# A change to a kernel

A Trainium2 kernel in raw Bass for eight cores. Each change is traced through the code before it is run; then its result is given, and at the end why.

## The inputs

From the reference program:

~~~python
D_MODEL = 1024
BATCH = 16
SEQ = 256
DEPTH = 2
DEC_BATCH = 8
DEC_SEQ = 1024
PAST_LEN = 256
GRID_W = 64
POOL_WINDOWS = (2, 4, 8, 16)
N_POOL_GROUPS = len(POOL_WINDOWS)
POOL_WIDTH = D_MODEL // 4
POOL_GROUP = POOL_WIDTH // N_POOL_GROUPS
ATTN_WIDTH = D_MODEL // 2
N_HEADS = 4
V_DIM = ATTN_WIDTH // N_HEADS
QK_DIM = V_DIM // 2
Q_BLOCK = 128
ROPE_BASE = 10000.0
ROPE_AXIS_DIM = QK_DIM // 2
CHUNK = 128
SGU_WIDTH = D_MODEL // 4
SGU_GROUPS = 4
SGU_GROUP_DIM = SGU_WIDTH // SGU_GROUPS
QK_WIDTH = N_HEADS * 2 * QK_DIM
IN_WIDTH = POOL_WIDTH + 2 * QK_WIDTH + ATTN_WIDTH + 2 * SGU_WIDTH
MIX_WIDTH = POOL_WIDTH + ATTN_WIDTH + SGU_WIDTH
SPLITS = (POOL_WIDTH, POOL_WIDTH + QK_WIDTH, POOL_WIDTH + 2 * QK_WIDTH,
          POOL_WIDTH + 2 * QK_WIDTH + ATTN_WIDTH)
D_FF = -(-8 * D_MODEL // (3 * 256)) * 256
N_MOD = 6
EPS = 1e-6
def setup_inputs(seed: int = 0) -> dict:
    key = jax.random.key(seed)
    ks = jax.random.split(key, 32)
    f32 = jnp.float32
    nrm = lambda k, shape, s: (jax.random.normal(k, shape, f32) * s)
    gain = lambda k, shape: 1.0 + 0.02 * jax.random.normal(k, shape, f32)
    return {
        "x_prompt": nrm(ks[0], (BATCH, SEQ, D_MODEL), 1.0),
        "x_sample": nrm(ks[1], (DEC_BATCH, DEC_SEQ, D_MODEL), 1.0),
        "cache_k": nrm(ks[2], (DEC_BATCH, DEPTH, PAST_LEN, N_HEADS, 2 * QK_DIM), 1.0),
        "cache_v": nrm(ks[3], (DEC_BATCH, DEPTH, PAST_LEN, N_HEADS, V_DIM), 1.0),
        "c": nrm(ks[4], (DEC_BATCH, D_MODEL), 1.0),
        "c_ctx": nrm(ks[5], (D_MODEL,), 1.0),
        "norm1_g": gain(ks[6], (DEPTH, D_MODEL)),
        "w_ada": nrm(ks[7], (DEPTH, D_MODEL, N_MOD * D_MODEL), 0.5 * D_MODEL ** -0.5),
        "b_ada": nrm(ks[8], (DEPTH, N_MOD * D_MODEL), 0.02),
        "w_in": nrm(ks[9], (DEPTH, D_MODEL, IN_WIDTH), D_MODEL ** -0.5),
        "w_pool": nrm(ks[10], (DEPTH, N_POOL_GROUPS, POOL_GROUP, POOL_GROUP), POOL_GROUP ** -0.5),
        "pool_scale": gain(ks[11], (DEPTH, POOL_WIDTH)),
        "lam_q1": nrm(ks[12], (DEPTH, QK_DIM), 0.1),
        "lam_k1": nrm(ks[13], (DEPTH, QK_DIM), 0.1),
        "lam_q2": nrm(ks[14], (DEPTH, QK_DIM), 0.1),
        "lam_k2": nrm(ks[15], (DEPTH, QK_DIM), 0.1),
        "subln_g": gain(ks[16], (DEPTH, V_DIM)),
        "sgu_norm_g": gain(ks[17], (DEPTH, SGU_WIDTH)),
        "w_sgu": nrm(ks[18], (DEPTH, SGU_GROUPS, CHUNK, CHUNK), CHUNK ** -0.5),
        "b_sgu": nrm(ks[19], (DEPTH, SGU_GROUPS, CHUNK), 0.02),
        "w_out": nrm(ks[20], (DEPTH, MIX_WIDTH, D_MODEL), MIX_WIDTH ** -0.5),
        "norm2_g": gain(ks[21], (DEPTH, D_MODEL)),
        "w_ffn_in": nrm(ks[22], (DEPTH, D_MODEL, 2 * D_FF), D_MODEL ** -0.5),
        "w_ffn_out": nrm(ks[23], (DEPTH, D_FF, D_MODEL), D_FF ** -0.5),
        "final_g": gain(ks[24], (D_MODEL,)),
    }
~~~

## The kernel

This version passes the check below. Parts that the changes do not touch are left out, as marked.

~~~python
import math
import numpy as np
import concourse.bass as bass
import concourse.mybir as mybir
from concourse.bass_utils import run_bass_kernel_spmd
F32 = mybir.dt.float32
BF16 = mybir.dt.bfloat16
AF = mybir.ActivationFunctionType
ALU = mybir.AluOpType
AX = mybir.AxisListType
D = 1024
NTOK = 1536
NT = 3
# ... lines 14 to 17 left out
PADW = 1584
# ... lines 19 to 31 left out
        self.seen = {}
    def up(self, key):
        self.n += self.step
        self.seen[key] = self.n
        return self.sem, self.step
    def at(self, key):
        return self.sem, (1 if self.plan is None else self.plan[key])
    def now(self):
        return self.sem, self.n
class Psum:
# ... lines 42 to 51 left out
    def take(self, key, *banks):
        assert key not in self.bank_of, key
        before = []
# ... lines 55 to 61 left out
        return [self.emptied(o) for o in before]
# ... lines 63 to 74 left out
    def emptied(self, key):
        return self.emptysem[self.bank_of[key]], (1 if self.plan is None else self.plan[key])
# ... lines 77 to 84 left out
def build(plan):
# ... lines 86 to 90 left out
    xin = din("xin", [NT, 2, 128, 4 * 512])
# ... lines 92 to 116 left out
    X = sb("X", [128, NT, 8, 512], F32)
# ... lines 118 to 143 left out
    STG = sb("STG", [128, 2, 1024], F32)
# ... lines 145 to 157 left out
    A_SH = 47328
    ARENA_BYTES = max(A_SH + 4 * PADW * 4, NFF * NTOK * 2)
# ... lines 160 to 169 left out
    PP = aview(A_SH, 2 * PADW * 4, F32).rearrange("p (j n) -> p j n", j=2)
    PA = aview(A_SH + 2 * PADW * 4, PADW * 4, F32)
    PB = aview(A_SH + 3 * PADW * 4, PADW * 4, F32)
    VN = aview(A_QT + 6144, 6144, BF16).rearrange("p (c n) -> p c n", c=12)
    EB = aview(A_SH + 8192, 12288, BF16).rearrange("p (i n) -> p i n", i=12)
    GROW = aview(A_SH + 4 * PADW * 4 - 512, 512, F32)
# ... lines 176 to 181 left out
    psum = Psum(nc, plan)
    counts = {}
    def count(name, step=1):
        counts[name] = Count(nc, name, plan, step)
        return counts[name]
# ... lines 187 to 206 left out
    pad_zero = count("pad_zero")
# ... lines 208 to 217 left out
    act_nb = count("act_nb")
    pool_ss = count("pool_ss")
    pool_rz = count("pool_rz")
    pe_sq = count("pe_sq")
    pe_pv = count("pe_pv")
    pe_nb = count("pe_nb")
    pe_piece = count("pe_piece")
    dve_lam = count("dve_lam")
    dve_mod = count("dve_mod")
    dve_xr = count("dve_xr")
    dve_rope = count("dve_rope")
    pool_qk = count("pool_qk")
    pool_sq = count("pool_sq")
    dve_pool = count("dve_pool")
    dve_nb = count("dve_nb")
# ... lines 233 to 238 stand in the diff
    within = lambda lo, hi: (min(lo // 512, 2), slice(lo - min(lo // 512, 2) * 512, hi - min(lo // 512, 2) * 512))
    def xs(m, lo, hi):
        t, cs = within(lo, hi)
        return X[:, t, m, cs]
    cond_of = (0, 1, 1)
    kcol_of_tile = (1280, 256, 768)
    def modap(l, i, k, c):
        return MOD[:, l, i * 8 + k, c:c + 1]
    FO_PARTS = ((0, 8), (8, 8), (16, 6))
    pieces = []
    def piece(key, src, nk=8):
        pieces.append((key, src, nk))
    W_IN_ORDER = (8, 0, 5, 6, 7, 3, 1, 4, 2)
    for j in range(4):
        piece(("ada", 0, j), w_ada[0, j])
    for l in range(2):
# ... lines 255 to 258 left out
            piece(("ada", l, j), w_ada[l, j])
        for pc in range(4):
            piece(("out", l, pc), w_out[l, pc])
        for jp in range(11):
            piece(("gate", l, jp), w_fi[l, jp])
            piece(("up", l, jp), w_fi[l, 11 + jp])
        for pc in range(4):
            for part, (kb, nk) in enumerate(FO_PARTS):
                piece(("fo", l, pc, part), w_fo[l, pc, :, kb * PIECE:(kb + nk) * PIECE], nk)
    ADA1_AT = {6: 0, 14: 2, 22: 4, 30: 6}
    ADA_MM = dict(zip((3, 13, 25, 37, 49, 61, 70, 80), range(8, 24, 2)))
    ADA_TURN = dict(zip((5, 17, 29, 41, 53, 63, 72, 82), range(8, 24, 2)))
    POOLED_AT = dict(zip((0, 2, 4, 7, 8, 18), [(j, t) for j in range(2) for t in range(NT)]))
    slot_of = {key: i % RING_SLOTS for i, (key, _, _) in enumerate(pieces)}
    piece_end = {}
    def ring(key):
# ... lines 275 to 281 stand in the diff
    def stat_bank(tag, t):
        return 5 if tag == ("n1", 0) or (tag == ("n1", 1) and t > 0) else (6, 7, 5)[t]
    def ada_home(j):
        off = (A_KT, A_KT + 4096, A_KT + 8192, A_QT + 8192)[j - 4]
        return aview(off, 4096, BF16)
    W7 = aview(A_QT, 4096, BF16).rearrange("p (k n) -> p k n", k=8)
    def ada1_home(j):
        i = j % 4
        if i < 2:
            return STG[:, i, :].bitcast(BF16)
        return POOLED[:].rearrange("p j n -> p (j n)")[:, 0:2048] if i == 2 else aview(NFF * NTOK * 2, 4096, BF16)
    VTF = aview(A_VT, 8192, F32).rearrange("p (i n) -> p i n", i=4)
    PAF = aview(A_SH + 2 * PADW * 4, 12288, F32).rearrange("p (i n) -> p i n", i=6)
    def normed_slot(l, w, t, k):
        if (l, w, t) == (0, 1, 0):
            return k
        if (l, w, t) == (0, 1, 1):
            return 4 + k % 4
        if (l, w, t) in ((0, 1, 2), (1, 1, 1), (1, 1, 2)):
            return 8 + k if k < 6 else k - 6
        return k % (2 * w)
    def normed(l, w, t, k):
        b = normed_slot(l, w, t, k)
        return TMPF[:, b, :] if b < 4 else VTF[:, b - 4, :] if b < 8 else PAF[:, b - 8, :]
    ON_DVE = ((0, 1, 5, 0), (0, 1, 7, 0))
    def hy(l, w, k, t):
        return (dve_hy if (l, w, k, t) in ON_DVE else act_hy).at((l, w, k, t))
    def next_norm(l):
# ... lines 310 to 316 stand in the diff
    ROTATED = [(l, i, half, t) for l in range(2) for i in QK_ORDER for half in range(2) for t in (1, 2)]
    rope_no = {key: n for n, key in enumerate(ROTATED)}
    BOUND_PARTS = [("k", None, None)] + [(kind, hh, t) for kind in "kq" for hh in range(2) for t in range(NT)]
    def bound_columns(kind, hh, t):
        if hh is None:
            return (0, 2, 20, 22)
        first = {"k": (40 + 8 * hh, 20 * hh + 4, 20 * hh + 12), "q": (56 + 8 * hh, 72 + 16 * hh, 72 + 16 * hh + 8)}[kind][t]
        return tuple(first + 2 * b for b in range(4))
    UNITS = []
    UNIT_ORDER = ((0, 0), (0, 2), (0, 1), (1, 2), (1, 0), (2, 2), (1, 1), (3, 2), (2, 0), (2, 1), (3, 0), (3, 1))
    for i, (h, part) in enumerate(UNIT_ORDER):
        if part == 2:
            UNITS.append(dict(i=i, h=h, nb=(h // 2) * 4 + h % 2, nkc=2, y0=0, halves=[(0, 256, 0, 1280, [10, 11]), (256, 256, 256, 1536, [12, 13])]))
        else:
            UNITS.append(dict(i=i, h=h, nb=(h // 2) * 4 + 2 + h % 2, nkc=10, y0=512 + part * 512,
                              halves=[(0, 512, 512 + part * 512, 0, list(range(10)))]))
# ... lines 333 to 362 left out
    def pe_program(e):
        state = {"fb": 0, "set": 0, "sq": 0}
# ... lines 365 to 386 left out
        def ada_turn(l, j, bank):
# ... lines 388 to 390 left out
            e.wait_ge(*psum.emptied(("ada", l, j)))
# ... lines 392 to 394 left out
        def stat(tag, m, t):
# ... lines 396 to 400 left out
            if pairs and m % 2 == 0:
                state["sq"] += 1
# ... lines 403 to 407 left out
            ins = e.matmul(PS[:, stat_bank(tag, t), :], ONES[:], SQB[state["sq"] % 4], start=(m == pairs), stop=(m == 7))
            state["sq"] += 1
# ... lines 410 to 413 left out
        def stat_ffn(t, i):
            key = ("stat", ("n1", 1), t)
            for w in psum.take(key, stat_bank(("n1", 1), t)):
                e.wait_ge(*w)
            e.wait_ge(*dve_acc.at((("n1", 1), 6, t)))
            e.matmul(PS[:, stat_bank(("n1", 1), t), :], ONES[:], XB[:, t, :], start=True, stop=False)
            e.wait_ge(*act_sq.at((("n1", 1), t, 7)))
            e.matmul(PS[:, stat_bank(("n1", 1), t), :], ONES[:], SQB[(state["sq"] + i) % 4], start=False, stop=True
                     ).then_inc(*psum.fill(key))
        def stat_last(s, i):
            key = ("stat", NF, s)
            for w in psum.take(key, NF_BANK[s]):
                e.wait_ge(*w)
            lo, hi = STRETCH[s]
            n, t = hi - lo, stretch_tile(s)
            e.wait_ge(*dve_acc.at((NF, 6, s)))
            e.matmul(PS[:, NF_BANK[s], 0:n], ONES[:], XB[:, t, lo - t * 512:hi - t * 512], start=True, stop=False)
            e.wait_ge(*act_sq.at((NF, s, 7)))
            e.matmul(PS[:, NF_BANK[s], 0:n], ONES[:], SQB[(state["sq"] + i) % 4][:, 0:n], start=False, stop=True
                     ).then_inc(*psum.fill(key))
        def next_bank(n=5):
            state["fb"] += 1
            return state["fb"] % n
# ... lines 437 to 490 left out
        def sgv_gate(l, t):
            e.wait_ge(*dve_vn.at((l, t)))
            for j in range(2):
                bk = next_bank()
                key = ("gate", l, t, j)
# ... lines 496 to 504 left out
        def bound_sums(l, batch, p):
# ... lines 506 to 510 left out
            for b, col in enumerate(bound_columns(*BOUND_PARTS[p])):
                ins = e.matmul(PS[:, 5, col:col + 2], SQB[state["sq"] % 4][:, b * 128:(b + 1) * 128], HALF2[:], start=True, stop=True)
            state["sq"] += 1
# ... lines 514 to 546 left out
        def pv(l, g):
            U, kc = STEPS[g]
            h, last = U["h"], U["nkc"] - 1
            e.wait_ge(*psum.emptied(("s", l, g)))
# ... lines 551 to 573 left out
            for w in psum.take(key, 7):
                e.wait_ge(*w)
            e.wait_ge(*dve_o.at((l, i, "scaled")))
            for blk in range(4):
                ins = e.matmul(PS[:, 7, blk * 128:(blk + 1) * 128], OSB[:, i % 2, blk, :], IDB[:], start=True, stop=True)
            ins.then_inc(*psum.fill(key))
        e.wait_ge(*act_sct.at("sct"))
        e.wait_ge(*memset_done.at("ones"))
        for j in range(0, 8, 2):
            ada(0, j, 6 + j // 2 % 2)
            if j < 4:
                for m in range(2 * j, 2 * j + 4):
                    stat(("n1", 0), m, 0)
            ada_turn(0, j, 6 + j // 2 % 2)
        for l in range(2):
# ... lines 589 to 599 stand in the diff
                for cc in range(4):
                    v_mm(l, t * 4 + cc)
                    if l == 0 and t < 2 and cc == 1:
                        for m in (range(4), range(4, 8))[t]:
                            stat(("n1", 0), m, t + 1)
                if l == 0:
                    if t == 0:
                        for m in range(4, 8):
                            stat(("n1", 0), m, 1)
                    for j in range(2):
                        group(("u", 0, j, t), ("in", 0, 7), j * 128, t)
            if l == 1:
                for j in range(2):
                    for t in range(NT):
                        group(("u", 1, j, t), ("in", 1, 7), j * 128, t)
# ... lines 615 to 618 left out
            for i in QK_ORDER:
# ... lines 620 to 623 left out
                for half in range(2):
                    for t in range(NT):
                        key = ("p1", l, i, half, t)
# ... lines 627 to 669 left out
            e.wait_ge(*pool_sgu.at((l, 1, NT - 1)))
            for g, (m, t) in enumerate(WO):
# ... lines 672 to 677 left out
                for k in range(8):
# ... lines 679 to 681 left out
                    if m == 0 and k == 5:
                        e.wait_ge(*psum.emptied(("yb", l, LAST_UNIT[t])))
# ... lines 684 to 690 left out
            state["fb"] = 0
            for t in range(NT):
                for j in range(4):
                    for name in ("gate", "up"):
# ... lines 695 to 701 left out
                        for k in range(8):
                            if j == 0 and name == "gate":
# ... lines 704 to 710 left out
            for jp in range(2, 11):
                n = 0
                for jj in range(2):
                    j = jp * 2 + jj
                    for base, name in ((0, "gate"), (3, "up")):
# ... lines 716 to 718 left out
                        for t in range(NT):
                            for w in psum.take((name + "f", l, j, t), base + t):
                                e.wait_ge(*w)
                        for k in range(8):
                            for t in range(NT):
# ... lines 724 to 727 left out
                        piece_end[pk] = (name + "f", l, j, NT - 1)
# ... lines 729 to 735 left out
            assert state["sq"] == SQ_BEFORE[l]
            e.wait_ge(*psum.emptied(("upf", l, NFF - 2, NT - 1)))
            state["fb"] = 4 if l == 0 else 3
            for m in range(6):
                pc = m // 2
                banks = [next_bank(5 if l == 0 else 4) for t in range(NT)]
                for t in range(NT):
                    for w in psum.take(("fo", l, m, t), banks[t]):
                        e.wait_ge(*w)
                for part in range(2):
                    pk = ("fo", l, pc, part)
                    e.wait_ge(*ring_in[slot_of[pk]].at(pk))
                    for k in range(8):
                        kk = part * 8 + k
                        for t in range(NT):
# ... lines 751 to 756 left out
                if m == 0:
                    e.wait_ge(*psum.emptied(("upf", l, NFF - 1, NT - 1)))
                for t in range(NT):
# ... lines 760 to 763 left out
                piece_end[pk] = ("fo", l, m, NT - 1)
            if l == 0:
                for some in (FO_LAST[0:1], FO_LAST[1:2], FO_LAST[2:]):
# ... lines 767 to 770 left out
                    for part, (kb, nk) in enumerate(FO_PARTS):
# ... lines 772 to 782 left out
                        if len(some) > 1 and part == 0:
                            stat_ffn(0, 16)
        for s, (lo, hi) in enumerate(STRETCH):
            for m in (6, 7):
# ... lines 787 to 789 left out
                for part, (kb, nk) in enumerate(FO_PARTS):
                    pk = ("fo", 1, 3, part)
                    e.wait_ge(*ring_in[slot_of[pk]].at(pk))
                    for k in range(nk):
                        ins = e.matmul(PS[:, bk, 0:hi - lo], ring(pk)[:, k, m % 2 * 128:m % 2 * 128 + 128],
                                       ACTB[:, kb + k, lo:hi], start=(kb + k == 0), stop=(kb + k == NFF - 1))
# ... lines 796 to 799 left out
    def act_program(e):
        def wait_x(tag, t, k):
            if tag == ("n1", 0):
                e.wait_ge(*x_in[2 * t + k // 4].at((t, k // 4)))
            elif tag[0] == "n2":
                e.wait_ge(*psum.emptied(("wo", tag[1], k, t)))
            else:
                e.wait_ge(*psum.emptied(("fo", 0 if tag == ("n1", 1) else 1, k, t)))
        def square_read(user):
# ... lines 809 to 815 left out
            return dve_acc.at((tag, m, t)) if tag in (("n1", 1), NF) else pe_sq.at((tag, t, m))
        def sq(tag, m, t):
            wait_x(tag, t, m)
            if tag in (("n1", 1), NF) and m == 0:
# ... lines 820 to 825 left out
            lo, hi = STRETCH[t] if tag == NF and m >= 6 else (t * 512, t * 512 + 512)
            e.activation(out=SQB[n % 4][:, 0:hi - lo], in_=xs(m, lo, hi), func=AF.Square).then_inc(*act_sq.up((tag, t, m)))
        def root(tag, t):
# ... lines 829 to 831 left out
            e.wait_ge(*psum.emptied(("stat", tag, t)))
# ... lines 833 to 839 left out
        def ev_pool(l, j, t):
            key = ("p1", l, 0, j, t)
            bk = psum.bank(key)
            if t == 0:
                dst = PP[:, j, 8:552].rearrange("p (s w) -> p s w", w=272)[:, :, 0:256]
                src = PS[:, bk, :].rearrange("p (s w) -> p s w", w=256)
            else:
                dst = PP[:, j, 552 + (t - 1) * 512:552 + t * 512]
# ... lines 848 to 850 left out
        def ev_qk(l, i, half, t):
            key = ("p1", l, i, half, t)
            bk = psum.bank(key)
            e.wait_ge(*psum.full(key))
            if t == 0:
# ... lines 856 to 861 left out
                e.wait_ge(*psum.emptied(key))
# ... lines 863 to 871 left out
        def stage_out(b, key):
# ... lines 873 to 877 left out
            e.activation(out=STG[:, b, 0:512], in_=PS[:, psum.bank(key), :], func=AF.Copy).then_inc(*psum.empty(key))
# ... lines 879 to 890 left out
        def sgv_gelu(l, t):
            key = ("sgv", l, t)
            e.wait_ge(*psum.full(key))
            if t > 0:
                e.wait_ge(*dve_vn.at((l, t - 1)))
# ... lines 896 to 905 left out
        def exp(l, g):
            U, kc = STEPS[g]
            key = ("s", l, g)
            if kc == 0:
                e.wait_ge(*psum.emptied(("bb", l, U["h"] // 2)))
# ... lines 911 to 922 left out
        def silu(l, j, t):
# ... lines 924 to 926 left out
            if len(xb_ffn) >= 3:
                e.wait_ge(*psum.emptied(xb_ffn[-3]))
            xb_ffn.append(("upf", l, j, t))
            e.activation(out=XB[:, b, :], in_=PS[:, psum.bank(key), :], func=AF.Silu).then_inc(*psum.empty(key))
        def gained(m, s):
            lo, hi = STRETCH[s]
            e.activation(out=xs(m, lo, hi), in_=xs(m, lo, hi), func=AF.Copy, scale=SVT[:, 48 + m:49 + m]).then_inc(*act_gain.up((m, s)))
        def root_last(s):
            n = STRETCH[s][1] - STRETCH[s][0]
            e.wait_ge(*psum.full(("stat", NF, s)))
            e.activation(out=rstd(NF, s), in_=PS[:, NF_BANK[s], 0:n], func=AF.Ln, scale=1.0 / D,
                         bias=EPSB[:]).then_inc(*psum.empty(("stat", NF, s)))
            e.wait_ge(*psum.emptied(("stat", NF, s)))
            e.activation(out=rstd(NF, s), in_=rstd(NF, s), func=AF.Exp, scale=-0.5).then_inc(*act_rstd.up((NF, s)))
# ... lines 941 to 947 left out
        for m in range(8):
            sq(("n1", 0), m, 0)
        e.wait_ge(*memset_done.at("ones"))
        root(("n1", 0), 0)
        for half in range(2):
# ... lines 953 to 958 left out
        for m in range(4):
            sq(("n1", 0), m, 1)
        stage_out(0, ("v", 0, 0))
        stage_out(1, ("v", 0, 1))
        for m in range(4, 8):
            sq(("n1", 0), m, 1)
# ... lines 965 to 971 left out
        for m in range(4):
            sq(("n1", 0), m, 2)
# ... lines 974 to 976 left out
        for m in range(4, 8):
            sq(("n1", 0), m, 2)
# ... lines 979 to 991 left out
        for l in range(2):
            if l == 1:
# ... lines 994 to 996 left out
                for t in range(NT):
# ... lines 998 to 1011 left out
                for j in range(2):
                    for t in range(NT):
                        ev_u(1, j, t)
            for i in QK_ORDER:
# ... lines 1016 to 1018 left out
                for half in range(2):
                    for t in range(NT):
# ... lines 1021 to 1029 left out
            for g, (m, t) in enumerate(WO):
                sq(n2, m, t)
# ... lines 1032 to 1040 left out
            for t in range(NT):
# ... lines 1042 to 1045 left out
            for j in range(4, NFF):
                for t in range(NT):
                    silu(l, j, t)
            tag = next_norm(l)
            for m in range(6):
                for t in range(NT):
                    sq(tag, m, t)
            if l == 0:
                for (m, t) in FO_LAST[:2]:
                    sq(tag, m, t)
# ... lines 1056 to 1058 left out
                for (m, t) in FO_LAST[2:]:
                    sq(tag, m, t)
        for s in range(len(STRETCH)):
            for m in (6, 7):
                if s > 0 and m == 6:
                    root_last(s - 1)
                sq(NF, m, s)
# ... lines 1066 to 1069 left out
    def dve_program(e):
# ... lines 1071 to 1077 left out
        def ada(l, j):
# ... lines 1079 to 1081 left out
            e.tensor_tensor(out=MOD[:, l, a0:a0 + 4, :].rearrange("p (a i) c -> p a i c", a=2),
                            in0=PS[:, psum.bank(key), 0:8].rearrange("p (i a c) -> p a i c", i=2, a=2),
                            in1=SVT[:, 128 + 48 * l + a0:132 + 48 * l + a0].rearrange("p (a i) -> p a i", a=2).unsqueeze(3).to_broadcast([128, 2, 2, 2]),
                            op=ALU.add).then_inc(*psum.empty(key))
            for (name, AA, goff, moff, first) in (("A1", A1, 16, 8, 4), ("A2", A2, 32, 32, 16)):
                if j in (first, first + 2):
                    n = (j - first) // 2
                    ks = slice(4 * n, 4 * n + 4)
                    e.wait_ge(*psum.emptied(key))
                    e.scalar_tensor_tensor(out=AA[:, l, ks, :], in0=MOD[:, l, moff + 4 * n:moff + 4 * n + 4, :], scalar=1.0,
                                           in1=SVT[:, goff + 8 * l + 4 * n:goff + 8 * l + 4 * n + 4].unsqueeze(2).to_broadcast([128, 4, 2]),
                                           op0=ALU.add, op1=ALU.mult).then_inc(*dve_mod.up((l, name, n)))
# ... lines 1094 to 1103 left out
        def affine(l, w, AA, shi, t, ks):
# ... lines 1105 to 1107 left out
            for k in ks:
                e.tensor_scalar(out=HY[:, k, tile(t)], in0=normed(l, w, t, k), scalar1=AA[:, l, k, c:c + 1],
                                scalar2=modap(l, shi, k, c), op0=ALU.mult, op1=ALU.add).then_inc(*dve_hy.up((l, w, k, t)))
        def gained(m, t):
            lo, hi = t * 512, t * 512 + 512
            e.wait_ge(*act_sq.at((NF, t, m)))
            e.tensor_scalar(out=xs(m, lo, hi), in0=xs(m, lo, hi), scalar1=SVT[:, 48 + m:49 + m], scalar2=None,
                            op0=ALU.mult).then_inc(*dve_acc.up(("gained", m, t)))
        def scaled(s, halves=(0, 1)):
            lo, hi = STRETCH[s]
            e.wait_ge(*act_rstd.at((NF, s)))
            e.wait_ge(*dve_acc.at(("gained", 5, stretch_tile(s))))
            e.wait_ge(*act_gain.at((7, s)))
            for half in halves:
                ks = slice(4 * half, 4 * half + 4)
                e.tensor_tensor(out=xs(ks, lo, hi), in0=xs(ks, lo, hi), in1=rstd(NF, s).unsqueeze(1).to_broadcast([128, 4, hi - lo]),
                                op=ALU.mult).then_inc(*dve_y.up((s, half)))
        def ev_qk(l, i, half, t):
            key = ("p1", l, i, half, t)
# ... lines 1127 to 1136 left out
        def shift_add(dst, src, lo, hi, sh_a, sh_b, p0=0, p1=128):
            e.tensor_tensor(out=dst[p0:p1, lo:hi], in0=src[p0:p1, lo + sh_a:hi + sh_a],
                            in1=src[p0:p1, lo + sh_b:hi + sh_b], op=ALU.add).then_inc(*dve_rope.up("shift"))
            e.wait_ge(*dve_rope.now())
        def pool_finish(l, j, half, src):
            p0, p1 = 64 * half, 64 * half + 64
            PJ = PP[p0:p1, j, :]
            seqs = lambda a, o, n: a[:, 8:552].rearrange("p (s w) -> p s w", w=272)[:, :, o:o + n]
            src = src[p0:p1]
            ends = ((src[:, 8:8 + 3 * 272].rearrange("p (s w) -> p s w", w=272)[:, :, 0:8], 0, 3),
                    (seqs(src, 248, 8), 8, 2), (src[:, 1568:1576].unsqueeze(1), 8, 1))
            for (a, ea, n) in ends:
                e.tensor_tensor(out=a, in0=a, in1=EDGE[p0:p1, j, ea:ea + 8].unsqueeze(1).to_broadcast([64, n, 8]),
                                op=ALU.mult).then_inc(*dve_rope.up("edge"))
            e.wait_ge(*dve_rope.now())
            e.scalar_tensor_tensor(out=POOLED[p0:p1, j, 0:512].rearrange("p (s w) -> p s w", w=256), in0=seqs(src, 0, 256),
                                   scalar=INVW[p0:p1, j:j + 1], in1=seqs(PJ, 0, 256), op0=ALU.mult, op1=ALU.subtract)
            e.scalar_tensor_tensor(out=POOLED[p0:p1, j, 512:1536], in0=src[:, 552:1576], scalar=INVW[p0:p1, j:j + 1],
# ... lines 1155 to 1164 stand in the diff
            if j == 1 and step == 1:
                shift_add(PB, PA, 2, PADW - 1, -1, 1)
            if j == 1 and step == 2:
                shift_add(PA, PB, 4, PADW - 3, -2, 2)
            if j == 1 and step == 3:
                shift_add(PB, PA, 8, PADW - 7, -4, 4, 64, 128)
            if j == 1 and step == 4:
                pool_finish(l, 1, 0, PA)
            if j == 1 and step == 5:
                pool_finish(l, 1, 1, PB)
        def bound_max(l, batch):
            key = ("bn", l, batch)
            e.wait_ge(*psum.full(key))
            for (col, nblk, dst) in ((0, 10, 12), (40, 4, 8), (56, 4, 0), (72, 8, 4)):
                ins = e.tensor_reduce(out=NB[:, batch, dst:dst + 4].rearrange("p (h r) -> p h r", h=2),
# ... lines 1180 to 1182 left out
            e.wait_ge(*psum.emptied(key))
        def bound_prod(l, batch):
# ... lines 1185 to 1188 left out
            e.wait_ge(*psum.emptied(key))
# ... lines 1190 to 1195 left out
        def bound_bias(l, batch):
# ... lines 1197 to 1200 left out
            e.wait_ge(*psum.emptied(key))
        def sgv_stats(l, t):
            gv = TMPF[:, 2:4, :].rearrange("p b n -> p (b n)")
            e.wait_ge(*psum.emptied(("sgv", l, t)))
# ... lines 1205 to 1209 left out
        def sgv_normed(l, t):
# ... lines 1211 to 1218 left out
            e.tensor_tensor(out=VN[:, t * 4:t * 4 + 4, :], in0=gv.rearrange("p (c n) -> p c n", c=4),
                            in1=GN[:, l, :].unsqueeze(1).to_broadcast([128, 4, 256]), op=ALU.mult).then_inc(*dve_vn.up((l, t)))
        def sgv_gate(l, t):
            for j in range(2):
                key = ("gate", l, t, j)
# ... lines 1224 to 1226 left out
                biased = (RSTD[:], STG[:, 0, 512:1024])[j]
                e.tensor_tensor(out=biased.rearrange("p (c n) -> p c n", c=4),
                                in0=PS[:, psum.bank(key), :].rearrange("p (c n) -> p c n", c=4),
                                in1=BSG[:, l * 2 + j, :].unsqueeze(1).to_broadcast([128, 4, 128]), op=ALU.add).then_inc(*psum.empty(key))
        def ev_v(l, c):
            key = ("v", l, c)
            if c < 4:
                e.wait_ge(*psum.emptied(key))
                e.tensor_copy(out=VT[:, 10 + c, :, 0:128], in_=STG[:, c % 2, 0:512].rearrange("p (h n) -> p h n", h=4)
# ... lines 1236 to 1240 left out
        def unit_out(l, U):
# ... lines 1242 to 1265 left out
            for n in range(3):
                e.wait_ge(*psum.emptied(("o", l, i, n)))
            e.scalar_tensor_tensor(out=OS[:, b, 0:4, :], in0=OS[:, b, 4:8, :], scalar=LAM[:, 8 + l:9 + l], in1=OS[:, b, 0:4, :],
                                   op0=ALU.mult, op1=ALU.add).then_inc(*dve_o.up((l, i, "y")))
# ... lines 1270 to 1272 left out
        def unit_square(l, U):
# ... lines 1274 to 1276 left out
            e.tensor_tensor(out=OS[:, b, 4:8, :], in0=OS[:, b, 0:4, :], in1=OS[:, b, 0:4, :], op=ALU.mult).then_inc(*dve_o.up((l, i, "sq")))
            e.wait_ge(*dve_o.at((l, i, "sq")))
            e.tensor_reduce(out=RZ[:, b, 12:16], in_=OS[:, b, 4:8, :], axis=AX.X, op=ALU.add).then_inc(*dve_o.up((l, i, "ss")))
# ... lines 1280 to 1292 left out
        def add_squares(tag, m, t, i):
            lo, hi = STRETCH[t] if tag == NF and m >= 6 else (t * 512, t * 512 + 512)
            tt = stretch_tile(t) if tag == NF and m >= 6 else t
            cs = slice(lo - tt * 512, hi - tt * 512)
            e.wait_ge(*act_sq.at((tag, t, 0) if m == 1 else (tag, t, m)))
            e.wait_ge(*act_sq.at((tag, t, m)))
            if m > 1:
                e.wait_ge(*dve_acc.at((tag, m - 1, tt)))
            acc = ACC[:, tt, cs]
            e.tensor_tensor(out=XB[:, tt, cs] if m == 6 else acc, in0=acc, in1=SQB[(sums_done[0] + i) % 4][:, 0:hi - lo],
                            op=ALU.add).then_inc(*dve_acc.up((tag, m, t)))
        def resid_last(m, s):
            key = ("fo", 1, m, s)
            lo, hi = STRETCH[s]
            e.wait_ge(*psum.full(key))
            e.scalar_tensor_tensor(out=xs(m, lo, hi), in0=PS[:, psum.bank(key), 0:hi - lo], scalar=modap(1, 5, m, min(s, 1)),
                                   in1=xs(m, lo, hi), op0=ALU.mult, op1=ALU.add).then_inc(*psum.empty(key))
        def resid(key, l, gi, m, t):
            e.wait_ge(*psum.full(key))
            e.scalar_tensor_tensor(out=X[:, t, m, :], in0=PS[:, psum.bank(key), :], scalar=modap(l, gi, m, cond_of[t]),
                                   in1=X[:, t, m, :], op0=ALU.mult, op1=ALU.add).then_inc(*psum.empty(key))
        def ffn(l, j, t):
            key = ("upf", l, j, t)
            e.wait_ge(*psum.full(key))
            e.wait_ge(*psum.emptied(("gatef", l, j, t)))
# ... lines 1318 to 1324 left out
        def lam_sums():
# ... lines 1326 to 1330 left out
            e.tensor_reduce(out=LAM[:, 0:4], in_=LV[:, 512:768].rearrange("p (a n) -> p a n", a=4), axis=AX.X,
                            op=ALU.add).then_inc(*dve_lam.up("sum"))
        def lam_values():
            e.wait_ge(*act_lam.at("exp"))
            for l in range(2):
                e.scalar_tensor_tensor(out=LAM[:, 8 + l:9 + l], in0=LAM[:, 5 + 2 * l:6 + 2 * l], scalar=-lam_init(l),
                                       in1=LAM[:, 4 + 2 * l:5 + 2 * l], op0=ALU.add, op1=ALU.subtract)
# ... lines 1338 to 1350 left out
        e.tensor_reduce(out=SEL[:].rearrange("p (a c) -> p a c", a=2), in_=IDF[:].rearrange("p (a h c) -> p a c h", a=2, h=2)[:, :, 0:2, :],
                        axis=AX.X, op=ALU.add)
# ... lines 1353 to 1382 left out
        for l in range(2):
            if l == 1:
                for t in range(NT):
                    if t > 0:
                        for cc in range(4):
                            ev_v(1, t * 4 + cc)
                    if t == 0:
                        norm(1, 1, 2, range(4))
                    sgv_stats(1, t)
                    if t == 0:
                        ev_v(1, 0)
                        ev_v(1, 1)
                        norm(1, 1, 2, range(4, 8))
                        ev_v(1, 2)
                        sgv_normed(1, 0)
# ... lines 1398 to 1409 stand in the diff
                    for t in range(1, NT):
# ... lines 1411 to 1418 stand in the diff
                        if i == 1 and n == 3:
                            bound_max(l, 0)
                            pool(l, 1, 2)
                        if i == 4 and n == 1:
                            pool(l, 1, 3)
                        if i == 4 and n == 2:
                            bound_prod(l, 0)
                        if i == 4 and n == 3:
                            pool(l, 1, 4)
                            bound_neg(l, 0)
                            pool(l, 1, 5)
                        if i == 2 and n == 1:
                            bound_bias(l, 0)
                        n += 1
            todo = [(-1, bound_max, (l, 1)), (5.5, gain_row, (l,)), (6.2, bound_prod, (l, 1)), (8.6, bound_neg, (l, 1)), (8.9, bound_bias, (l, 1))]
# ... lines 1434 to 1452 left out
            for t in range(NT):
# ... lines 1454 to 1457 left out
            for jp in range(2, 11):
                for n in range(4):
# ... lines 1460 to 1464 left out
                    if n % 2 == 1:
                        for t in range(NT):
# ... lines 1467 to 1469 left out
            for m in range(6):
                for t in range(NT):
                    resid(("fo", l, m, t), l, 5, m, t)
                    if m > 1:
                        add_squares(tag, m - 1, t, 3 * (m - 2) + t)
                    if l == 1 and m > 0:
                        gained(m - 1, t)
            if l == 0:
                for n, (m, t) in enumerate(FO_LAST):
                    resid(("fo", l, m, t), l, 5, m, t)
                    if n == 0:
                        for t1 in range(NT):
                            add_squares(tag, 5, t1, 12 + t1)
                    if m == 6:
                        add_squares(tag, 6, t, 15 + 2 * t)
                    if n == 1:
                        norm(1, 1, 0, range(8))
                norm(1, 1, 1, range(8))
        resid_last(6, 0)
        for t in range(NT):
            add_squares(NF, 5, t, 12 + t)
            gained(5, t)
        for s in range(len(STRETCH)):
# ... lines 1493 to 1500 stand in the diff
    def pool_program(e):
        def ada_pair(p):
            if p == 0:
                for j in range(2):
                    e.wait_ge(*dve_xr.at((("n2", 0), 1 + j, 7)))
                    e.wait_ge(*stg_out[j].at(("p1", 0, 4, j, 0)))
            elif p == 1:
                e.wait_ge(*psum.full(("wo", 0, 7, NT - 1)))
            else:
                e.wait_ge(*psum.full(("ada", 1, 2 * p - 4)))
            for j in (2 * p, 2 * p + 1):
                e.dma_start(out=ada1_home(j), in_=w_ada[1, j]).then_inc(*ada_in[j % 4].up(j))
        def first_ada_piece(j):
            e.dma_start(out=ada_home(j), in_=w_ada[0, j]).then_inc(*ada_first[j - 4].up(j))
        def gated(l, t):
            for j in range(2):
                biased = (RSTD[:], STG[:, 0, 512:1024])[j]
# ... lines 1518 to 1525 stand in the diff
                    gated(l, 1 if i == 3 else 2)
                for t in (1, 2):
                    rk = (l, i, half, t)
                    b = rope_no[rk] % 2
                    h = 2 * (i - 1) + half if i < 3 else 2 * (i - 3) + half
                    dst = QT[:, h, t * 512:t * 512 + 512] if i < 3 else KT[:, h, kcol_of_tile[t]:kcol_of_tile[t] + 512]
                    e.wait_ge(*psum.emptied(("p1",) + rk))
                    e.wait_ge(*psum.emptied(("rope",) + rk))
                    e.tensor_tensor(out=dst, in0=TMPF[:, 2 * b, :], in1=TMPF[:, 2 * b + 1, :], op=ALU.add).then_inc(*pool_qk.up(rk))
        def pair_sum(l, m, t):
            n = SQ_BEFORE[l] - 24 + 8 * t + m
            tag = ("n2", l)
            e.wait_ge(*act_sq.at((tag, t, m)))
            e.tensor_tensor(out=SQB[n % 4], in0=SQB[(n - 1) % 4], in1=SQB[n % 4], op=ALU.add).then_inc(*pool_sq.up((tag, t, m)))
        def head_root(l, U):
# ... lines 1541 to 1543 left out
            e.tensor_scalar(out=RZ[:, b, 12:16], in0=RZ[:, b, 12:16], scalar1=128.0 * EPS, scalar2=None,
                            op0=ALU.add).then_inc(*pool_ss.up((l, i)))
            e.wait_ge(*pool_ss.at((l, i)))
            e.tensor_tensor(out=RZ[:, b, 16:20], in0=RZ[:, b, 12:16], in1=NEGH[:].to_broadcast([128, 4]),
                            op=ALU.pow).then_inc(*pool_rz.up((l, i)))
        roots_due = [[(l, U["square"] + 1, U) for U in UNITS] for l in range(2)]
        def head_roots(l, before):
            while roots_due[l] and roots_due[l][0][1] < before:
                head_root(l, roots_due[l].pop(0)[2])
        e.memset(NEGH[:], -0.5).then_inc(*pool_ss.up("negh"))
        e.wait_ge(*pool_ss.at("negh"))
        in_slot = [None] * RING_SLOTS
        for key, src, nk in pieces:
            if key[0] in ("gate", "up") and key[2] < 2:
                n = 2 * key[2] + (key[0] == "up")
                if n == 0:
                    head_roots(key[1], len(STEPS) + 9)
# ... lines 1561 to 1567 stand in the diff
                    e.wait_ge(*x_in[2].at((1, 0)))
                    e.dma_start(out=W7, in_=w_in[0, 7].rearrange("p (k n) -> p k n", k=8)).then_inc(*u_in.up("u"))
                    e.wait_ge(*x_in[4].at((2, 0)))
                    e.dma_start(out=ROPEC[:], in_=c_ropec).then_inc(*const_pool.up("ropec"))
                    e.dma_start(out=ROPES[:], in_=c_ropes).then_inc(*const_pool.up("ropes"))
                    e.dma_start(out=WPBD[:].rearrange("p j n -> p (j n)"), in_=w_pool).then_inc(*const_pool.up("wpool"))
                    e.dma_start(out=WST[:].rearrange("p j n -> p (j n)"), in_=w_sT).then_inc(*const_pool.up("wst"))
                    e.dma_start(out=PM[:], in_=c_pm).then_inc(*const_pool.up("all"))
                    e.wait_ge(*hy(0, 1, 7, 1))
                    e.wait_ge(*psum.full(("ada", 0, 6)))
                else:
                    e.wait_ge(*psum.full(("fo", 0, 7, NT - 1)))
                for (a, n) in ((0, 8), (264, 16), (536, 16), (1576, 8)):
                    ins = e.memset(PP[:, :, a:a + n], 0.0)
                ins.then_inc(*pad_zero.up(l))
                for cc in range(2):
# ... lines 1584 to 1587 left out
            if key[0] == "gate" and key[1] == 0 and key[2] in (4, 5, 7, 9):
                ada_pair((4, 5, 7, 9).index(key[2]))
            if key == ("in", 0, W_IN_ORDER[0]):
                for j in range(4, 8):
                    first_ada_piece(j)
            i = slot_of[key]
            if in_slot[i] is not None and in_slot[i][0] == "ada" and in_slot[i][2] >= 8:
                head_roots(in_slot[i][1], {j: g for g, j in ADA_MM.items()}[in_slot[i][2] // 2 * 2])
            if in_slot[i] is not None and in_slot[i][0] == "out":
                head_roots(in_slot[i][1], len(STEPS) + 9)
            if in_slot[i] is not None and in_slot[i][0] == "in" and in_slot[i][2] in QK_ORDER:
                rotated(*in_slot[i][1:])
            if in_slot[i] is not None and (in_slot[i][0] == "fo" and in_slot[i][3] < 2):
                e.wait_ge(*pe_piece.at(in_slot[i]))
            elif in_slot[i] is not None:
# ... lines 1603 to 1608 stand in the diff
                e.dma_start(out=X[:, t, 4 * half:4 * half + 4, :], in_=xin[t, half].rearrange("p (i n) -> p i n", i=4)
                            ).then_inc(*x_in[2 * t + half].up((t, half)))
        def store_v(l, c):
            key = ("v", l, c)
            e.wait_ge(*psum.emptied(key))
            e.dma_start(out=nv_o[c // 2, l, (c % 2) * 128:(c % 2) * 128 + 128, :], in_=STG[:, c % 2, 0:512]
                        ).then_inc(*stg_out[c % 2].up(key))
        e.dma_start(out=SVT[:], in_=svt_d).then_inc(*const_first.up("sv"))
        e.dma_start(out=IDF[:], in_=c_ident).then_inc(*const_first.up("ident"))
        load_x(0)
        e.wait_ge(*ring_in[slot_of[("in", 0, 5)]].at(("in", 0, 5)))
        load_x(1)
        e.dma_start(out=GN[:].rearrange("p l n -> p (l n)"), in_=sgn).then_inc(*const_gn.up("gn"))
        for c in range(3):
            store_v(0, c)
# ... lines 1624 to 1630 left out
        for l in range(2):
# ... lines 1632 to 1634 left out
            for h in range(4):
                key = ("p1", l, 3 + h // 2, h % 2, 0)
                e.wait_ge(*psum.emptied(key))
                e.dma_start(out=nk_o[l, h], in_=STG[:, h % 2, 0:512]).then_inc(*stg_out[h % 2].up(key))
            e.wait_ge(*dve_pool.at((l, 1)))
            e.dma_start(out=GROW, in_=subln[l]).then_inc(*grow_in.up(l))
        for s, (lo, hi) in enumerate(STRETCH):
            for half in range(2):
                ks = slice(4 * half, 4 * half + 4)
                e.wait_ge(*dve_y.at((s, half)))
                e.dma_start(out=yout[:, ks, lo:hi], in_=xs(ks, lo, hi)).then_inc(*y_out.up((s, half)))
        e.wait_ge(*y_out.at((4, 1)))
        for b in range(2):
            e.wait_ge(*stg_out[b].at(("p1", 1, 4, b, 0)))
# ... lines 1649 to 1672 left out
def _consts():
# ... lines 1674 to 1694 left out
    for j in range(2):
        for half in range(2):
# ... lines 1697 to 1699 left out
            L = 1024
            tt = np.arange(L)
            lo = np.clip(tt - w // 2, 0, L)
            hi = np.clip(tt + w - w // 2, 0, L)
            cnt = (hi - lo).astype(np.float32)
# ... lines 1705 to 1712 left out
def kernel(x_prompt, x_sample, cache_k, cache_v, c, c_ctx, norm1_g, w_ada, b_ada, w_in,
# ... lines 1714 to 1740 left out
    for i in range(_ncores):
# ... lines 1742 to 1751 left out
        m["xin"] = np.ascontiguousarray(x.reshape(NT, 512, 2, 4, 128).transpose(0, 2, 4, 3, 1)).reshape(NT, 2, 128, 2048)
# ... lines 1753 to 1771 left out
~~~

## The check

Each version is built for the chip and then run in the instruction-level simulator with its race detector on. The run must end, and the outputs must be finite and agree with the reference within bounds. A version can fail by a data race, a semaphore race, a deadlock, NaN or inf, wrong values, a read of memory that it has not written, or a refusal by the build. The simulator fills memory that was never written with NaN and refuses most reads of bytes that still belong to an earlier tile.

## Change 1, to the kernel above

~~~diff
--- before.py
+++ after.py
@@ -233,6 +233,7 @@
     dve_bn = count("dve_bn")
     dve_vn = count("dve_vn")
     pool_sgu = count("pool_sgu")
+    pool_sums = count("pool_sums")
     dve_o = count("dve_o")
     dve_acc = count("dve_acc")
     tile = lambda t: slice(t * 512, (t + 1) * 512)
@@ -275,7 +276,7 @@
         return RING[:, slot_of[key], :].rearrange("p (k n) -> p k n", k=8)
     WO = [(m, t) for t in range(NT) for m in range(8)]
     FO_LAST = [(m, t) for t in range(NT) for m in (6, 7)]
-    STRETCH = ((0, 512), (512, 768), (768, 1024), (1024, 1280), (1280, 1536))
+    STRETCH = ((0, 512), (512, 768), (768, 1024), (1024, 1344), (1344, 1536))
     stretch_tile = lambda s: STRETCH[s][0] // 512
     NF = ("nf",)
     NF_BANK = (6, 7, 5, 4, 6)
@@ -310,7 +311,8 @@
         return ("n1", 1) if l == 0 else ("nf",)
     def rstd(tag, t):
         if tag == NF and t > 0:
-            return STG[:, (t - 1) // 2, 512 + (t - 1) % 2 * 256:768 + (t - 1) % 2 * 256]
+            lo, hi = STRETCH[t]
+            return STG[:, lo // 512 - 1, 512 + lo % 512:512 + lo % 512 + hi - lo]
         return (RSTD[:], STG[:, 0, 512:1024], STG[:, 1, 512:1024])[t]
     SQ_BEFORE = (24 + 26 + 24, 24 + 26 + 24 + 21 + 26 + 24)
     QK_ORDER = (3, 1, 4, 2)
@@ -589,11 +591,11 @@
             state["fb"] = 3
             for t in range(NT):
                 sgv_mm(l, t, (lambda: stat_ffn(1, 18)) if l == 1 and t == 0 else None)
-                if l == 1 and t == 0:
-                    stat_ffn(2, 20)
-                    state["sq"] += 21
                 for half in range(2):
                     group(("p1", l, 0, half, t), ("in", l, 0), half * 128, t)
+                    if l == 1 and t == 0 and half == 0:
+                        stat_ffn(2, 20)
+                        state["sq"] += 21
                 if l == 0 and t == 1:
                     for m in range(4):
                         stat(("n1", 0), m, 2)
@@ -1155,10 +1157,9 @@
                                    in1=PJ[:, 552:1576], op0=ALU.mult, op1=ALU.subtract).then_inc(*dve_pool.up((l, j)))
         def pool(l, j, step):
             if j == 0 and step == 0:
-                shift_add(PA, PP[:, 0, :], 1, PADW, -1, 0)
-                shift_add(PB, PA, 2, PADW - 1, -1, 1, 64, 128)
+                e.wait_ge(*pool_sums.at((l, 4)))
+                pool_finish(l, 0, 0, PA)
             if j == 0 and step == 1:
-                pool_finish(l, 0, 0, PA)
                 pool_finish(l, 0, 1, PB)
             if j == 1 and step == 0:
                 shift_add(PA, PP[:, 1, :], 1, PADW, -1, 0)
@@ -1398,12 +1399,11 @@
                         ev_v(1, 3)
                     else:
                         sgv_normed(1, t)
-            e.wait_ge(*pad_zero.at(l))
-            pool(l, 0, 0)
-            pool(l, 0, 1)
             if l == 0:
                 lam_values()
             sgv_gate(l, 0)
+            e.wait_ge(*pad_zero.at(l))
+            e.wait_ge(*dve_vn.at((l, NT - 1)))
             for i in QK_ORDER:
                 n = 0
                 for half in range(2):
@@ -1411,8 +1411,12 @@
                         ev_qk(l, i, half, t)
                         if i == 3 and n == 1:
                             sgv_gate(l, 1)
+                        if i == 3 and n == 2:
+                            pool(l, 0, 0)
                         if i == 3 and n == 3:
+                            pool(l, 0, 1)
                             pool(l, 1, 0)
+                        if i == 1 and n == 0:
                             pool(l, 1, 1)
                         if i == 1 and n == 1:
                             sgv_gate(l, 2)
@@ -1493,8 +1497,8 @@
             if s > 0:
                 resid_last(6, s)
                 scaled(s - 1, (0,))
+            add_squares(NF, 6, s, 15 + 2 * s)
             resid_last(7, s)
-            add_squares(NF, 6, s, 15 + 2 * s)
             if s > 0:
                 scaled(s - 1, (1,))
         scaled(4)
@@ -1518,8 +1522,18 @@
                 e.wait_ge(*psum.emptied(("gate", l, t, j)))
                 e.wait_ge(*psum.emptied(("u", l, j, t)))
                 e.tensor_tensor(out=UT[:, j, tile(t)], in0=biased, in1=UT[:, j, tile(t)], op=ALU.mult).then_inc(*pool_sgu.up((l, j, t)))
+        def moving_sums(l):
+            e.wait_ge(*pad_zero.at(l))
+            for t in range(NT):
+                e.wait_ge(*psum.emptied(("p1", l, 0, 0, t)))
+            e.tensor_tensor(out=PA[:, 1:PADW], in0=PP[:, 0, 0:PADW - 1], in1=PP[:, 0, 1:PADW], op=ALU.add).then_inc(*pool_sums.up((l, 2)))
+            e.wait_ge(*pool_sums.at((l, 2)))
+            e.tensor_tensor(out=PB[64:128, 2:PADW - 1], in0=PA[64:128, 1:PADW - 2], in1=PA[64:128, 3:PADW],
+                            op=ALU.add).then_inc(*pool_sums.up((l, 4)))
+            e.wait_ge(*pool_sums.at((l, 4)))
         def rotated(l, i):
             if i == 3:
+                moving_sums(l)
                 gated(l, 0)
             for half in range(2):
                 if half == 1 and i in (3, 1):
@@ -1561,7 +1575,6 @@
                     for t in range(2):
                         for m in (1, 3, 5, 7):
                             pair_sum(key[1], m, t)
-                pair_sum(key[1], 2 * n + 1, 2)
             if key in (("in", 0, 3), ("in", 1, 7)):
                 l = key[1]
                 if l == 0:
@@ -1603,6 +1616,8 @@
                 e.wait_ge(*psum.full(piece_end[in_slot[i]]))
             e.dma_start(out=RING[:, i, 0:nk * PIECE], in_=src).then_inc(*ring_in[i].up(key))
             in_slot[i] = key
+            if key[0] in ("gate", "up") and key[2] < 2:
+                pair_sum(key[1], 4 * key[2] + 2 * (key[0] == "up") + 1, 2)
     def sp_program(e):
         def load_x(t):
             for half in range(2):
~~~

### Trace

1. The diff, hunk by hunk.
- New counter `pool_sums`.
- `STRETCH`: the last two stretches become 320 and 192 columns.
- `rstd`: the `STG` slice is derived from `STRETCH`.
- PE: `stat_ffn(2, 20)` and `state["sq"] += 21` move behind the group `("p1", 1, 0, 0, 0)`; bank 5, `XB`, `SQB`.
- DVE `pool`: j=0 step 0 loses its two `shift_add` calls, gains a wait on `pool_sums`, and takes the first `pool_finish`.
- DVE layer start: the two pool calls leave, `pad_zero` moves behind `sgv_gate(l, 0)`, and a `dve_vn` wait is added.
- DVE `i == 3`: step (0,0) at n=2, then (0,1) and (1,0) at n=3; (1,1) moves to i=1, n=0.
- DVE tail: `add_squares(NF, 6, s, ...)` precedes `resid_last(7, s)`.
- Pool: `moving_sums` at the head of `rotated(l, 3)`.
- Pool: the t=2 `pair_sum` moves from before to after the DMA of its gate or up piece.

2. Stretches. s=1 gives `STG[:, 0, 512:768]`, s=2 `[0, 768:1024]`, s=3 `[1, 512:832]`, s=4 (1344 % 512 = 320) `[1, 832:1024]`. The slices are disjoint and their widths equal hi-lo. `within(1344, 1536)` gives tile 2, slice 320:512, and `stretch_tile(4)` = 2. A 320-column output fits one 512-column bank. `XB` and `ACC` use the same lo and hi. Nothing overruns.

3. Does moving `stat_ffn(2, 20)` make a cycle? DVE later stands at `norm(1, 1, 2, range(4))` until this statistic exists. The group put in front needs HY of t=0, which is formed from what `norm(1, 1, 0, range(8))` writes inside the FO_LAST loop. Its bank comes from `next_bank()`, 0 to 4, whose earlier `fo` contents DVE empties through `resid`, all before `norm(1, 1, 2, range(4))`. `state["fb"] = 3` makes the group's `next_bank()` return 4; the body of `sgv_mm` is left out, but a 1024-column result needs two banks. Bank 5 goes from the t=1 statistic to t=2 as before. No printed call between the old and new place touches `state["sq"]`, so the index stays (sq+20)%4. No cycle appears.

4. The new Pool sums. `PA[:, 1:PADW]` has 1583 columns, from `0:PADW - 1` and `1:PADW`: the old lo=1, shifts -1 and 0. PB columns 2:1583 read 1:1582 and 3:1584 on partitions 64 to 127: the old shifts -1 and 1. All operands are fp32 in SBUF, legal for GpSimd. The second op reads partitions the same cores wrote, and the wait on `(l, 2)` stands between them; the Trainium skill's GPSIMD page demands a wait only when a different core wrote them.

5. Is PP complete when Pool reads it? The pads 0:8, 264:280, 536:552, 1576:1584 and the data 8:264, 280:536, 552:1576 tile all 1584 columns. The pads come from Pool's memset, with `pad_zero.at(l)` awaited. The data come from ACT, awaited through `psum.emptied(("p1", l, 0, 0, t))` for all three t. The increment line in `ev_pool` is left out, but that key is the bank's own release, which follows the read by the instruction that writes PP.

6. Who else holds the PA and PB bytes? PAF begins at PA and spans 12288 bytes; PA plus PB span 12672. PAF carries normed data for (0,1,2), (1,1,1) and (1,1,2), read by ACT to form HY. Formerly DVE's own place in program order helped; now Pool writes. The t=2 p1 group contracts over every HY k of that tile, so its full bank follows all those reads, ACT empties it afterwards, and Pool waits for that release. Tile 1 is covered by its own key.

7. Other aliases in layer 1. `ACTB` spans 67584 bytes and reaches into PA and PB; its last readers precede `("fo", 0, 7, NT - 1)`, awaited by Pool before the memset. `ada1_home` for j%4=3 lies at 67584 to 71680, inside PB; its matmuls precede the p1 groups on PE, where the TensorE page says matmuls complete in program order. `GROW` is the last 512 bytes of PB; its DMA still waits for `dve_pool.at((l, 1))`, and DVE gets there only past `pool_sums`. Layer 0's EB readers are far earlier on PE.

8. DVE consumption. `e.wait_ge(*pool_sums.at((l, 4)))` covers both sums, so `pool_finish(l, 0, 0, PA)` and, at n=3, the one on PB are ordered. `shift_add(PA, PP[:, 1, :], ...)` overwrites PA only after DVE's finish of half 0 and after Pool's read of PA for PB, awaited. Step (1,1) writes PB at i=1, n=0, after PB was finished; step (1,2) follows at i=1, n=3.

9. Waits lost with the removed block. The pool steps contained `dve_rope.now()` waits, which also separated the sgv reads of TMPF[2:4] from `ev_qk` writing TMPF. `e.wait_ge(*dve_vn.at((l, NT - 1)))` now does that. For l=1 `sgv_normed(1, 2)` precedes in the same program. For l=0 the call is in lines left out; `ev_qk` reuses TMPF, so it has to come earlier.

10. Can DVE at n=2 and Pool deadlock? `moving_sums` waits only on Pool's earlier memset and on ACT's releases. `gated(l, 0)` follows and needs `sgv_gate(l, 0)`, which DVE has already issued before its QK loop. DVE waits for nothing from rotation beyond what it waited for already. No loop closes.

11. `pair_sum` after the DMA: m = 4*jp + 2*up + 1 gives 1, 3, 5, 7, the old 2n+1. Pool now first waits for the evicted piece. RING_SLOTS is left out, but WO runs t outermost and needs all four `out` pieces resident, so it is at least 4. The latest victim of `gate 0` is then `out 0`, whose last use is wo(1, 2). The pair sum for m=1 already needed `act_sq` of (t=2, m=1), which requires wo(1, 2) emptied. The same holds for wo(3, 2), wo(5, 2), wo(7, 2). The new order adds no dependency.

12. DVE tail. `add_squares(NF, 6, s)` waits for ACT's sq(6, s). ACT first runs `root_last(s-1)`, which needs `stat_last(s-1)`: the sums of s-1 and sq(7, s-1), both finished in the previous pass. At s=0 it needs only resid_last(6, 0). Nothing before sq(6, s) needs `resid_last(7, s)`; PE's fo(1, 7, s) does not either. The m=6 sum still waits `dve_acc` for m=5 of tile tt. No cycle.

13. Weighing. No fault was found. The riskiest new access is Pool writing PA and PB over PAF; the wait on `psum.emptied(("p1", l, 0, 0, t))` closes it. What remains uncertain is in left-out lines: the l=0 place of `sgv_normed`, the banks of `sgv_mm`, and the ACT order around root 2. The forecast is a pass.

Verdict before the run: it passes the check (chance of passing: 82 in 100).

### Result

The version passed the check. It also gave the right result on a Trainium2 chip.

## Why change 1 passed

A near version failed with a data race:

~~~text
RaceCondition: Serialization hazard (Pool instruction with Q7 core 0 reading SBUF partitions 64-79 then Pool instruction with Q7 core 4 reading SBUF partitions 64-79): the earlier instruction is Pool instruction #37 and engine Pool is only synchronized with Pool instructions through #36 when the current instruction issues; two Q7 cores both reading, or both writing, the same 16 SBUF partitions at the same time can corrupt data and hang the Pool engine (seen on trn2 hardware). Make the Pool engine wait for the earlier instruction's completion before it issues the current one.
Earlier instruction:
[cut]
~~~

From that version to this one:

~~~diff
--- before.py
+++ after.py
@@ -1404,4 +1404,5 @@
             sgv_gate(l, 0)
             e.wait_ge(*pad_zero.at(l))
+            e.wait_ge(*dve_vn.at((l, NT - 1)))
             for i in QK_ORDER:
                 n = 0
@@ -1530,4 +1531,5 @@
             e.tensor_tensor(out=PB[64:128, 2:PADW - 1], in0=PA[64:128, 1:PADW - 2], in1=PA[64:128, 3:PADW],
                             op=ALU.add).then_inc(*pool_sums.up((l, 4)))
+            e.wait_ge(*pool_sums.at((l, 4)))
         def rotated(l, i):
             if i == 3:
~~~

The riskiest place is the change of partition range on Pool. The PB sum takes `PA[64:128, ...]`, and Pool's Q7 cores are counted from the operand's start partition. Core 0 therefore handles partitions 64-79. In an instruction that starts at partition 0, core 4 handles them. Consecutive Pool instructions are no barrier between cores, as the Trainium skill's GPSIMD page says. The message supplies the further rule: two cores reading, or both writing, the same 16 partitions at once can corrupt data and hang Pool, so Pool must wait for the earlier completion.

Two waits meet that rule. `e.wait_ge(*pool_sums.at((l, 2)))` separates the full-width PA sum from the PB sum. The closing `e.wait_ge(*pool_sums.at((l, 4)))` in `moving_sums` separates the PB sum from what follows, `gated(l, 0)`, whose `tensor_tensor` spans all partitions.

The near version lacked that last wait. Its message sets core 0 on 64-79 in #37 against core 4 on 64-79 next, with Pool synchronized only through #36. Core 0 on 64-79 means an operand that starts at partition 64, and of the Pool instructions printed only the PB sum has one; the next Pool compute instruction after it is the first product of `gated(l, 0)`. DVE's wait on the same count does not hold Pool. The other line that the near version lacked, `e.wait_ge(*dve_vn.at((l, NT - 1)))`, is a DVE wait and does not hold Pool either. In the kernel before the change these sums were DVE `shift_add` calls, so no Q7 core ran them.

The trace in hindsight. The forecast was right, but not through the risk that mattered. Step 6's trace of PA and PB over PAF shows no fault, but it does not touch the hazard that the message reports.

Step 4 is false: "The second op reads partitions the same cores wrote". The PA sum starts at 0, so cores 4 to 7 wrote partitions 64-127; the PB sum starts at 64, so cores 0 to 3 read them. Step 10 is false: "waits only on Pool's earlier memset and on ACT's releases". `moving_sums` also waits twice on `pool_sums`, and the second of these is the line the near version lacked.

The banks of `sgv_mm` in step 3, the layer-1 ada matmuls in step 7 and the layer-0 `sgv_normed` in step 9 rested on left-out lines; the pass shows no fault there.

To carry over. When work moves to Pool with an operand that starts at a partition other than 0, recount the Q7 cores from that start, and check for a Pool wait on the neighbouring instruction's completion both before and after it.
